# A change to a kernel

A Trainium2 kernel in raw Bass. Each change is traced through the code before it is run; then its result is given, and at the end why.

## The inputs

From the reference program:

~~~python
D_MODEL = 1024
BATCH = 1
SEQ = 512
DEPTH = 1
DEC_BATCH = 8
DEC_SEQ = 8
PAST_LEN = 2048
PAGE_SIZE = 128
N_HEADS_A = 8
HEAD_DIM_A = 64
ROT_DIM = HEAD_DIM_A // 4
ROPE_THETA = 500000.0
N_HEADS_IDX = 4
IDX_DIM = 64
IDX_W_SCALE = (N_HEADS_IDX * IDX_DIM) ** -0.5
TOPK_MAX = 256
Q_BLOCK = 128
N_HEADS_B = 4
KEY_DIM_B = 128
VAL_DIM_B = 128
CHUNK_B = 16
WIDTH_A = N_HEADS_A * HEAD_DIM_A
WIDTH_B = N_HEADS_B * VAL_DIM_B
KEYW_B = N_HEADS_B * KEY_DIM_B
D_FF = ((8 * D_MODEL // 3 + 127) // 128) * 128
EPS = 1e-6
IN_SIZES = (WIDTH_A, WIDTH_A, WIDTH_A, N_HEADS_IDX * IDX_DIM, IDX_DIM, N_HEADS_IDX, KEYW_B, KEYW_B, WIDTH_B, WIDTH_B, D_MODEL, D_MODEL)
IN_OFFSETS = tuple(int(o) for o in np.cumsum(IN_SIZES)[:-1])
N_IN = int(sum(IN_SIZES))
kernel_name = 'dsa_hgrn2_gated_macaron_step'
~~~

The reference program's inputs, by name, type and shape:

~~~text
x_prompt: float32 [1, 512, 1024]
x_sample: float32 [8, 8, 1024]
cache_k: float32 [1, 160, 128, 8, 64]
cache_v: float32 [1, 160, 128, 8, 64]
cache_idx_k: float32 [1, 160, 128, 64]
state_hgrn: float32 [1, 8, 4, 128, 128]
page_table: int32 [8, 16]
ffn1_norm: float32 [1, 1024]
ffn1_w_gate: float32 [1, 1024, 2816]
ffn1_w_up: float32 [1, 1024, 2816]
ffn1_w_down: float32 [1, 2816, 1024]
mix_norm: float32 [1, 1024]
w_in: float32 [1, 1024, 5956]
q_norm: float32 [1, 64]
k_norm: float32 [1, 64]
hgrn_lb: float32 [2, 512]
hgrn_o_norm: float32 [1, 128]
w_proj_attn: float32 [1, 512, 1024]
w_proj_hgrn: float32 [1, 512, 1024]
w_out: float32 [1, 1024, 1024]
ffn2_norm: float32 [1, 1024]
ffn2_w_gate: float32 [1, 1024, 2816]
ffn2_w_up: float32 [1, 1024, 2816]
ffn2_w_down: float32 [1, 2816, 1024]
~~~

## The kernel

This version passes the check below. Parts that the changes do not touch are left out, as marked.

~~~python
from contextlib import ExitStack
import numpy as np
import concourse.bass as bass
from concourse import mybir
F32 = mybir.dt.float32
F32R = mybir.dt.float32r
BF16 = mybir.dt.bfloat16
I32 = mybir.dt.int32
ALU = mybir.AluOpType
ACT = mybir.ActivationFunctionType
AX_X = mybir.AxisListType.X
P = 128
D = 1024
SEQ = 512
NB, NQ = 8, 8
NS = NB * NQ
T = NS + SEQ
HT = T // 2
PAST, PAGE = 2048, 128
NPG = PAST // PAGE
HA, DH = 8, 64
HI, DI = 4, 64
ROT = DH // 4
HR = ROT // 2
TOPK = 256
TOPK_P = min(TOPK, SEQ // 4)
TOPK_S = min(TOPK, (PAST + NQ) // 4)
HB, KD, VD = 4, 128, 128
# ... lines 29 to 36 left out
NT = 1 + SEQ // P
TILE_AT = [0] + [NS + P * i for i in range(SEQ // P)]
IDX_SCALE = float((HI * DI) ** -0.5)
UNIT = 16 * P
# ... lines 41 to 47 stand in the diff
    units = []
    def ffn(f):
        gate, up, down = f"ffn{f}_w_gate", f"ffn{f}_w_up", f"ffn{f}_w_down"
# ... lines 51 to 63 left out
    for i, (at, n) in enumerate(TOKEN_COLS):
# ... lines 65 to 82 left out
TOKEN_COLS = [(OIQ, 256), (OIK, DI + HI), (OK_, 256), (OK_ + 256, 256), (OQ, 256), (OV, 256),
              (OQ + 256, 256), (OV + 256, 256)]
NTOK = len(TOKEN_COLS)
# ... lines 86 to 92 left out
C_ID, C_ONE = 0, P
C_COS = C_ONE + P
C_SIN = C_COS + NT * HR
C_OWN = C_SIN + NT * HR
# ... lines 97 to 101 left out
C_END = C_ROW + 2
PG16 = NB * NPG // 8
PG4 = NB * NPG // 4
LEVELS = [0, 1, 2, 4, 8, 16, 32, 64]
# ... lines 106 to 118 left out
    for at in (0, NS):
# ... lines 120 to 138 left out
def build(nc, w, out):
    units = weight_units(w)
    U = len(units)
    at_unit = {(kind, i): u for u, (kind, i, _, _) in enumerate(units)}
# ... lines 143 to 145 left out
    with ExitStack() as ctx:
# ... lines 147 to 159 left out
        ps = ctx.enter_context(nc.psum_tensor("ps", [P, 8, 512], F32))
        flat = ps[:, :, :].rearrange("p b n -> p (b n)")
        cst, _ = sb("cst", [P, C_END])
        lmask, _ = sb("lmask", [P, len(LEVELS) * P], I32)
        gains, _ = sb("gains", [P, 3, DC])
        gain_q, _ = sb("gain_q", [P, 2, DH])
        bound, _ = sb("bound", [P, 2, HB])
        gain_o, _ = sb("gain_o", [P, 1])
        lbs, _ = sb("lbs", [P, 2, HB])
        page_row, _ = sb("page_row", [P, PG16], I32)
        kv_row, _ = sb("kv_row", [P, PG4], I32)
        rows_b, _ = sb("rows_b", [P, 4 * P], BF16)
        ident_b, _ = sb("ident_b", [P, P], BF16)
        n_at = place[0]
        n_hi, _ = sb("n_hi", [P, DC, T], F32R)
        n_lo, _ = sb("n_lo", [P, DC, T], F32R)
        raw_at = place[0]
        raw, _ = sb("raw", [P, NRAW, UNIT])
        w_lo, _ = sb("w_lo", [P, NRAW, UNIT], F32R, at=raw_at)
        w_hi, _ = sb("w_hi", [P, NW, UNIT], F32R)
        small, _ = sb("small", [P, 96])
        stat, _ = sb("stat", [P, 24])
        eps_col = small[:, 63:64]
        rms, _ = sb("rms", [P, T])
        rms_tok, _ = sb("rms_tok", [P, 2, NT])
        x_at = place[0]
        xT, _ = sb("xT", [P, DC, T])
        qT, e = sb("qT", [P, 4, T], at=x_at)
        kT, _ = sb("kT", [P, 4, T], at=e)
# ... lines 189 to 196 left out
        yout, _ = sb("yout", [P, NT, D], at=e)
        xin, _ = sb("xin", [P, NT, D], at=free_at)
        stage, e = sb("stage", [P, 2, NT, 256], at=free_at)
# ... lines 200 to 204 left out
        bias_p, e = sb("bias_p", [P, 128 + 256 + 384 + 512], BF16, at=bias_p_at)
# ... lines 206 to 230 left out
        g_head, e = sb("g_head", [P, 3, HT], at=e)
        assert e <= mix_at + 75008
        v_own, e = sb("v_own", [NS, 2, NB, VD], at=bias_at - 4 * (256 + 384 + 512))
# ... lines 234 to 237 left out
        GATES_AT = (6, 0, 2, 4)
# ... lines 239 to 246 left out
        g_ring, _ = sb("g_ring", [P, 2, 2 * T], at=v_at)
        g_last, _ = sb("g_last", [P, 2 * T], at=a_end)
# ... lines 249 to 254 left out
        listed, _ = sb("listed", [P, TOPK_S], at=e)
        prob_p, e = sb("prob_p", [P, 2, SEQ], at=kpT_at)
# ... lines 257 to 272 left out
        gates, e = sb("gates", [P, 8, 2, T], at=e)
# ... lines 274 to 277 left out
        assert e <= free_at + 41472
        ident = cst[:, C_ID:C_ID + P]
# ... lines 280 to 294 stand in the diff
            return g_last[:, :] if n == 7 else g_ring[:, n % 2, :]
# ... lines 296 to 315 left out
        TURNS, TURNS_OF = [], [[] for _ in range(NTOK)]
        for i, (at, n) in enumerate(TOKEN_COLS):
# ... lines 318 to 348 left out
        S = sem
# ... lines 350 to 352 left out
            def link(ins):
                count[0] += 1
                ins.then_inc(chain, 1)
                eng.wait_ge(chain, count[0])
# ... lines 357 to 359 left out
        def cols(t):
            return slice(TILE_AT[t], TILE_AT[t] + rows(t))
# ... lines 362 to 369 left out
        X_IN = (32, 16, 16, 16)
# ... lines 371 to 375 left out
        def _(sp):
            def load_unit(u):
                if u >= NRAW:
                    sp.wait_ge(S("unit_done"), u - NRAW + 1)
                for at, k, n, src in units[u][3]:
                    dst = raw[:, u % NRAW, at:at + k * n].rearrange("p (k n) -> p k n", k=k)
                    sp.dma_start(dst, src).then_inc(S(f"w_landed{u % NRAW}"), 16)
            sp.dma_start(cst[:, 0:C_COS], w["cst"][:, 0:C_COS]).then_inc(S("cst_in"), 16)
            sp.dma_start(xin[0:NS, 0, :], w["x_sample"].rearrange("b q d -> (b q) d")).then_inc(S("quarter_in0"), 16)
            for m in range(4):
                sp.dma_start(xin[:, 1:NT, 256 * m:256 * m + 256], w["x_prompt"][0].rearrange("(t p) d -> p t d", p=P)
                             [:, :, 256 * m:256 * m + 256]).then_inc(S(f"quarter_in{m}"), 16)
# ... lines 388 to 390 left out
            sp.dma_start(cst[:, C_COS:], w["cst"][:, C_COS:]).then_inc(S("small_in"), 16)
# ... lines 392 to 398 left out
            def store_piece(i):
                sp.wait_ge(S("gate_out"), i + 1)
                at = i % 4 * HT
# ... lines 402 to 412 stand in the diff
            pool.memset(eps_col, EPS).then_inc(S("eps_in"), 1)
            done = [0]
            def lows(last):
                while done[0] <= min(last, U - 1):
                    u = done[0]
                    n = units[u][2]
                    pool.wait_ge(S("w_hi_done"), u + 1)
                    for at in range(0, n, 512):
# ... lines 421 to 436 stand in the diff
                pair, n = m // 8, m % 8
# ... lines 438 to 453 left out
            def attention_pages():
                pool.wait_ge(S("o_gated"), HB)
                pool.wait_ge(S("o_sq_used"), HB)
# ... lines 457 to 460 left out
                pool.wait_ge(S("page_rows"), 1)
# ... lines 462 to 481 stand in the diff
                for m in range(K_RING, K_RING + 9):
# ... lines 483 to 485 left out
                for pair in range(1, 4):
# ... lines 487 to 489 left out
                    for n in range(1, 8):
# ... lines 491 to 494 left out
                        if pair == 3 and n == 3:
# ... lines 496 to 508 stand in the diff
                else:
# ... lines 510 to 528 left out
            def feature_scales(g):
                for r in range(3):
                    lows(at_unit["feat", 3 * g + r] + 1)
                    for a in range(2):
# ... lines 533 to 535 left out
                        pool.tensor_tensor(z, z, rms[:, :], ALU.mult).then_inc(S("feat_scaled"), 1)
# ... lines 537 to 540 left out
            def decays(g):
                for L in range(1, len(LEVELS)):
                    for a in range(2):
# ... lines 544 to 547 left out
                            pool.wait_ge(S(f"decayed{a}"), 2 * (7 * g + L - 1))
# ... lines 549 to 556 stand in the diff
            state_load(0)
# ... lines 558 to 567 stand in the diff
        def _(act):
            done = [0]
            def split(last):
                while done[0] <= min(last, U - 1):
                    u = done[0]
                    n = units[u][2]
                    act.wait_ge(S(f"w_landed{u % NRAW}"), landed(u))
                    if u >= NW:
                        act.wait_ge(S("unit_done"), u - NW + 1)
                    act.activation(w_hi[:, u % NW, :n], raw[:, u % NRAW, :n], ACT.Copy).then_inc(S("w_hi_done"), 1)
                    done[0] += 1
            def halved(k, c):
                act.wait_ge(S("x_version"), NORM_BASE[k] + c + 1)
                act.activation(n_hi[:, c, :], xT[:, c, :], ACT.Copy, scale=gains[:, k, c:c + 1]).then_inc(S("n_hi_done"), 1)
# ... lines 582 to 588 left out
            def norm(k):
# ... lines 590 to 592 left out
                act.activation(halves(rms[:, :]), bank_pair(SS_BANK[k]), ACT.Sqrt, scale=1.0 / D,
                               bias=eps_col).then_inc(S("rms_done"), 1)
# ... lines 595 to 627 left out
            def token_major():
# ... lines 629 to 631 left out
                for i in range(2):
                    first, n = i * HI * DI, TOKEN_COLS[i][1]
                    for t in range(NT):
                        ins = act.activation(stage[:, i, t, :n], ps[:, t, first:first + n], ACT.Copy,
                                             scale=rms_tok[:, 1, t:t + 1])
# ... lines 637 to 641 left out
                for i in range(2, NTOK):
# ... lines 643 to 660 left out
                    if i in NORMED:
                        act.wait_ge(S("qk_ss"), NORMED.index(i) + 1)
                        act.activation(small[:, 20:40], small[:, 0:20], ACT.Sqrt, scale=1.0 / DH,
                                       bias=eps_col).then_inc(S("qk_rms"), 1)
# ... lines 665 to 668 left out
            def turn_copies(turns):
                for m in turns:
                    n, dst, _ = TURNS[m]
# ... lines 672 to 676 left out
            def index():
# ... lines 678 to 682 left out
                def prompt(m):
                    width = P * (2 + m // 4)
# ... lines 685 to 715 left out
            def features(g):
# ... lines 717 to 740 left out
                for r in range(3):
# ... lines 742 to 745 left out
                    for a in range(2):
                        act.activation(halves((key, query, out_gate)[r][:, 2 * g + a, :]), bank_pair(4 * ((r + 1) % 2) + 2 * a),
                                       ACT.Copy).then_inc(S("feat_raw"), 1)
                    split(u + 2)
                    shaped(r)
            def gate_out(i):
                n = i // 4
                if i % 4 == 3:
# ... lines 754 to 782 stand in the diff
                    act.activation(k_rows[:, a, 1:NT, :], ps[:, 4 + a, :].rearrange("p (t k) -> p t k", t=4), ACT.Copy)
                    act.activation(k_rows[0:NS, a, 0, :], ps[0:NS, 6 + a, 0:KD], ACT.Copy).then_inc(S("k_rows_done"), 1)
                if g:
# ... lines 786 to 793 stand in the diff
                    act.wait_ge(S("state_done"), 4 * h + 4)
                    act.dma_start(out[5][0, 0, h], state[:, a, 1, :]).then_inc(S(f"state_out{a}"), 16)
                    act.wait_ge(S("o_out"), h + 1)
                    act.activation(query[:, h, :], oT[:, h, :], ACT.Square).then_inc(S("o_sq_done"), 1)
            def output_norm():
                act.wait_ge(S("o_sq_used"), HB)
                act.activation(halves(o_rms[:, :]), bank_pair(0), ACT.Sqrt, scale=1.0 / VD,
                               bias=eps_col).then_inc(S("o_rms_done"), 1)
            def prompt_attention():
                def turned(m):
                    width = P * (1 + m // 4)
                    act.wait_ge(S("pp_turned"), m + 1)
                    if m:
                        act.wait_ge(S("pv_done"), m)
                    act.activation(probT_p[:, :, :, :].rearrange("p e s q -> p e (s q)")[:, :, 0:width],
                                   ps[:, 4:6, 0:width], ACT.Copy).then_inc(S("ppT_done"), 1)
                gate_out(IN_HEADS)
# ... lines 811 to 833 stand in the diff
                            act.wait_ge(S(f"state_s_out{b}"), 32)
# ... lines 835 to 837 left out
            def sample_attention():
                def keys(g):
                    for m in range(4 * g, 4 * g + 4, 2):
# ... lines 841 to 843 left out
                        act.activation(kpT[:, m % KPT, :], ps[:, KP_BANK[m % 2], :], ACT.Copy).then_inc(S("kpT_even"), 1)
                def probabilities(pair):
# ... lines 846 to 848 left out
                    for half in range(2):
                        part = slice(HALF_S * half, HALF_S * half + HALF_S)
                        act.activation(prob[:, part], flat[:, part], ACT.Exp, scale=DH ** -0.5, bias=stat[:, 9:10],
                                       accum_out=stat[:, 10 + half:11 + half]).then_inc(S(f"sp_exp{half}"), 1)
                    act.activation(prob[:, PAST:], ps[:, 6, 0:NS], ACT.Exp, scale=DH ** -0.5, bias=stat[:, 9:10],
                                   accum_out=stat[:, 12:13]).then_inc(S("sp_exp"), 1)
                def turned(pair):
                    for j in (0, 2, 4):
                        act.wait_ge(S("sp_turned"), 5 * pair + j + 1)
# ... lines 858 to 864 stand in the diff
                            ins = act.activation(probT_new[:, :], ps[0:NS, 4, 0:P], ACT.Copy)
# ... lines 866 to 875 left out
            def projections():
# ... lines 877 to 884 stand in the diff
                    split(at_unit["out", g] + 1)
# ... lines 886 to 909 left out
            for m in range(2):
                act.wait_ge(S(f"stored{m}"), 16 * sum(len(stores(v)) for v in range(m, NTOK, 2)))
# ... lines 912 to 919 left out
            for g in range(DC // 2):
                if g == 0:
# ... lines 922 to 930 stand in the diff
            act.dma_start(xT[:, :, :].rearrange("p c t -> p (c t)"), scratch_x).then_inc(S("x_back"), 16)
# ... lines 932 to 937 left out
        def _(dve):
# ... lines 939 to 1053 left out
            def index():
# ... lines 1055 to 1065 left out
                for m in range(12):
                    t, h = 2 + m // 4, m % 4
                    width = P * t
# ... lines 1069 to 1086 left out
                dve.tensor_tensor(score_s[NS:P, HALF_S:], newsc[NS:P, 1, 0:NQ], cst[NS:P, C_NEW:C_NEW + NQ],
# ... lines 1088 to 1091 left out
            searches = [(score_p[:, SCORE_AT[t]:SCORE_AT[t] + P * t], TOPK_P, P) for t in range(2, NT)]
            searches.append((score_s[:, :], TOPK_S, P))
# ... lines 1094 to 1100 stand in the diff
                    if n < k // 8:
                        if taken[0] < 2 * PROMPT_ROUNDS:
# ... lines 1103 to 1115 left out
            def biases():
# ... lines 1117 to 1119 left out
                dve.tensor_scalar(bias_p[:, P:], score_p[:, :], TAKEN, -BIG, ALU.not_equal,
                                  ALU.mult).then_inc(S("prompt_biased"), 1)
# ... lines 1122 to 1139 left out
            def whole_rounds():
                dve.memset(small[:, 82:83], TAKEN)
                link(dve.tensor_scalar(whole[:, :], score_s[:, :], small[:, 81:82], None, ALU.is_lt))
                link(dve.copy_predicated(kept_s[:, :], whole[:, :], small[:, 82:83].to_broadcast([P, HALF_S + NQ])))
            def last_round():
                link(dve.match_replace(kept_s[:, :], small[:, 88:96], kept_s[:, :], TAKEN))
# ... lines 1146 to 1171 left out
            def heads(g):
# ... lines 1173 to 1182 left out
                if g:
                    dve.wait_ge(S("head_read"), 2 * g)
                for L in range(1, len(LEVELS)):
                    for a in range(2):
# ... lines 1187 to 1200 left out
                        if h == 0 and L == 1:
                            take(EARLY)
                        level_out(a, L - 1)
                for a in range(2):
                    h = 2 * g + a
                    dve.wait_ge(S(f"level_done{a}"), 8 * g + 8)
                    dve.wait_ge(S(f"decayed{a}"), 14 * (g + 1))
                    dve.tensor_tensor(q_lev[:, a, :], query[:, h, :], decay[:, h, :], ALU.mult)
# ... lines 1209 to 1214 stand in the diff
                        dve.wait_ge(S("state_added"), 4 * h + i + 1)
                        if i == 1 and g:
# ... lines 1217 to 1224 left out
                        else:
                            dve.tensor_copy(state[:, a, 0, :], ps[:, 2, 0:VD]).then_inc(S("state_done"), 1)
                for a in range(2):
# ... lines 1228 to 1231 left out
                    dve.wait_ge(S("head_read"), h + 1)
# ... lines 1233 to 1247 left out
            def prompt_attention():
                def scaled(m):
                    width = P * (1 + m // 4)
                    st = 8 * (m % 2)
# ... lines 1252 to 1257 left out
                def collect(m):
                    t, hp = 1 + m // 4, m % 4
                    dve.wait_ge(S("pv_done"), m + 1)
                    dve.tensor_copy(aT[:, hp, cols(t)], ps[:, 6, 0:P]).then_inc(S("pa_out"), 1)
                for m in range(STEPS):
                    width = P * (1 + m // 4)
                    st = 8 * (m % 2)
# ... lines 1265 to 1289 stand in the diff
                    if m == 13:
                        dve.wait_ge(S("o_rms_done"), 1)
# ... lines 1292 to 1305 left out
            def sample_attention():
# ... lines 1307 to 1313 left out
                def maxima_of(pair, at, first, banks):
                    dve.wait_ge(S("kp_used"), 8 * pair + 2 * (first + banks))
# ... lines 1316 to 1318 left out
                def maxima(pair):
# ... lines 1320 to 1323 left out
                    dve.tensor_scalar(stat[:, 9:10], stat[:, 8:9], -DH ** -0.5, None, ALU.mult).then_inc(S("sp_max"), 1)
                def inverse(pair):
# ... lines 1326 to 1330 left out
                    link(dve.tensor_reduce(stat[:, 14:15], stat[:, 10:13], AX_X, ALU.add))
                    link(dve.reciprocal(stat[:, 15:16], stat[:, 14:15]))
                def turned(pair):
                    for j in (1, 3):
                        dve.wait_ge(S("sp_turned"), 5 * pair + j + 1)
# ... lines 1336 to 1342 stand in the diff
                    if pair:
                        dve.wait_ge(S("o_rows_turned"), pair)
                    dve.tensor_scalar(o_rows[:, :, :], ps[:, 7, 0:2 * P].rearrange("p (r n) -> p r n", r=2),
                                      stat[:, 15:16], None, ALU.mult).then_inc(S("o_rows_done"), 1)
# ... lines 1347 to 1357 left out
                def a_split(part):
                    dve.wait_ge(S("kp_used"), 32)
                    link(dve.tensor_copy(a_hi[:, :, part], aT[:, :, part]))
                    dve.tensor_tensor(a_lo[:, :, part], aT[:, :, part], a_hi[:, :, part].bitcast(F32),
                                      ALU.subtract).then_inc(S("a_split"), 1)
# ... lines 1363 to 1455 left out
        def _(pe):
# ... lines 1457 to 1633 left out
            def index():
# ... lines 1635 to 1649 left out
                def dots(ph):
                    pe.wait_ge(S("ipT_done"), 4 * ph + 4)
                    if ph:
                        pe.wait_ge(S("rel_done"), 2 * ph)
                    else:
                        pe.wait_ge(S("iq_both"), 16)
                        pe.wait_ge(S("weigh_done"), 1)
                    for i in range(4):
                        for e in range(2):
                            ins = pe.matmul(ps[32 * i:32 * i + 32, 2 + e, :], iq_s[DI * e:DI * e + DI, 4 * (ph % 2) + i, :],
                                            ipT[DI * e:DI * e + DI, (4 * ph + i) % 8, :], start=True, stop=True)
                    ins.then_inc(S("dots_done"), 1)
# ... lines 1662 to 1699 left out
            def features(g):
# ... lines 1701 to 1708 left out
                for r in range(3):
                    u = at_unit["feat", 3 * g + r]
                    hi, lo = unit(u)
                    if r == 0 and g == 0:
                        pe.wait_ge(S("turned_out"), len(TURNS))
                        pe.wait_ge(S("stage_done"), NTOK)
                    if r == 0 and g:
                        pe.wait_ge(S("feat_raw"), 6)
                    if r == 1:
                        pe.wait_ge(S("stage_done"), i + 1)
                    if r == 2:
                        pe.wait_ge(S("feat_raw"), 6 * g + 2)
                    for a in range(2):
                        for k in range(DC):
                            at = k * 256 + a * P
                            for t in range(2):
                                ins = product(ps[:, 4 * ((r + 1) % 2) + 2 * a + t, 0:HT], hi[:, at:at + P], lo[:, at:at + P],
                                              n_hi[:, k, t * HT:(t + 1) * HT], n_lo[:, k, t * HT:(t + 1) * HT],
                                              k == 0, k == DC - 1)
                    ins.then_inc(S("unit_done"), 1)
# ... lines 1729 to 1738 stand in the diff
                                  n_hi[:, k, t * HT:(t + 1) * HT], n_lo[:, k, t * HT:(t + 1) * HT],
                                  k == 0, k == DC - 1)
                if part[-1] == 1:
                    ins.then_inc(S("unit_done" if i % 4 == 3 else "gate_half"), 1)
            def heads(g):
# ... lines 1744 to 1747 left out
                else:
                    pe.wait_ge(S("feat_ready"), 2)
# ... lines 1750 to 1756 stand in the diff
                        if L:
# ... lines 1758 to 1761 left out
                        if LEVELS[L] < NQ:
                            pe.matmul(ps[0:NS, 6 + a, 0:NS], k[:, 0:NS], q[:, 0:NS], start=True, stop=True)
                        for t in range(1, NT):
# ... lines 1765 to 1771 stand in the diff
                    for t in range(NT):
                        dst = ps[0:NS, 6 + a, 0:KD] if t == 0 else ps[:, 4 + a, P * (t - 1):P * t]
                        ins = pe.transpose(dst, k_lev[:, a, cols(t)], ident)
                    ins.then_inc(S("k_turned"), 1)
# ... lines 1776 to 1788 stand in the diff
                            pe.wait_ge(S("state_done"), 4 * h + i - 1)
                        pe.matmul(ps[:, 2 + i % 2, 0:VD], k_rows[:, a, i + 1, :], v[i + 1], start=True,
# ... lines 1791 to 1801 stand in the diff
                        ins = pe.matmul(o_s[:, NQ * b:NQ * b + NQ], state_s[:, a, b, :], q_lev[:, a, NQ * b:NQ * b + NQ],
                                        start=False, stop=b == NB - 1)
                    ins.then_inc(S("o_summed"), 1)
                    pe.wait_ge(S("v_own_done"), h + 1)
                    pe.wait_ge(S("k_rows_done"), 2 * g + 2)
                    if a:
                        pe.wait_ge(S("state_done"), 4 * h + 4)
                    for m in range(2):
                        ins = pe.matmul(ps[:, 2 + m if a else 5 + 2 * m, :], k_rows[0:NS, a, 0, :],
                                        v_own[:, a, 4 * m:4 * m + 4, :], start=True, stop=True)
# ... lines 1812 to 1818 stand in the diff
                        ins = pe.matmul(ps[32 * h:32 * h + 32, t, 0:HT], ones[:, 0:32],
                                        query[:, h, t * HT:(t + 1) * HT], start=True, stop=True)
                    ins.then_inc(S("o_sq_used"), 1)
            def o_spread(h):
# ... lines 1823 to 1825 left out
                for t in range(2):
                    ins = pe.matmul(ps[:, 6 + t, 0:HT], ones[32 * h:32 * h + 1, :],
                                    o_rms[32 * h:32 * h + 1, t * HT:(t + 1) * HT], start=True, stop=True)
                ins.then_inc(S("o_spread"), 1)
            def prompt_attention():
# ... lines 1831 to 1844 stand in the diff
                    pe.wait_ge(S("pp_done"), m + 1)
                    if m:
                        pe.wait_ge(S("ppT_done"), m)
                    for e in range(2):
                        for s in range(t):
                            ins = pe.transpose(ps[:, 4 + e, s * P:(s + 1) * P], prob_p[:, e, s * P:(s + 1) * P], ident)
                    ins.then_inc(S("pp_turned"), 1)
                def values(m):
                    t, hp = 1 + m // 4, m % 4
                    pe.wait_ge(S("ppT_done"), m + 1)
                    if m:
                        pe.wait_ge(S("pa_out"), m)
                    for s in range(t):
                        for e in range(2):
                            ins = pe.matmul(ps[64 * e:64 * e + 64, 6, 0:P], v_tok[:, s, DH * (2 * hp + e):DH * (2 * hp + e + 1)],
                                            probT_p[:, e, s, :], start=s == 0, stop=s == t - 1)
                    ins.then_inc(S("pv_done"), 1)
                pe.wait_ge(S("o_out"), HB)
# ... lines 1863 to 1877 stand in the diff
                values(STEPS - 1)
            def sample_attention():
                pe.wait_ge(S("q_blk_done"), 1)
                pe.wait_ge(S("pa_out"), 16)
                pe.wait_ge(S("gate_out"), 4 * HA)
# ... lines 1883 to 1893 left out
                def dots(pair, n):
                    kc, par, g = n // 2, n % 2, 8 * pair + n
                    if n == 0 and pair:
                        pe.wait_ge(S("sp_exp"), pair)
                        pe.wait_ge(S("sp_exp1"), pair)
                    if par == 0:
                        mine = slice(NS * (kc // 2), NS * (kc // 2) + NS)
                        pe.matmul(ps[:, kc, :], rows_b[mine, pair * P:(pair + 1) * P],
                                  bias_s[mine, 512 * (kc % 2):512 * (kc % 2) + 512],
                                  start=True, stop=False, skip_group_check=True)
                    pe.wait_ge(S("kpT_even"), 2 * g + 2)
                    pe.wait_ge(S("kpT_odd"), 2 * g + 2)
                    for hp in range(4):
                        ins = pe.matmul(ps[32 * hp:32 * hp + 32, kc, :], q_blk[:, pair, hp, par, :],
                                        kpT[:, (4 * g + hp) % KPT, :], start=False, stop=par == 1, skip_group_check=True)
                    ins.then_inc(S("kp_used"), 1)
# ... lines 1910 to 2085 left out
~~~

## The check

Each version is built for the chip and then run in the instruction-level simulator with its race detector on. The run must end, and the outputs must be finite and agree with the reference within bounds. A version can fail by a data race, a semaphore race, a deadlock, NaN or inf, wrong values, a read of memory that it has not written, or a refusal by the build. The simulator fills memory that was never written with NaN and refuses most reads of bytes that still belong to an earlier tile.

## Change 1, to the kernel above

~~~diff
--- before.py
+++ after.py
@@ -41,7 +41,7 @@
 N_IDX = HI * DI + DI + HI
 NRAW, NW = 3, 2
 def gate_quarter(n):
-    return (3, 2, 0, 1)[n // 2]
+    return (n // 2 + 3) % 4
 def weight_units(w):
     def cols(name, rows, at, n):
         return w[name][rows[0]:rows[1], at:at + n].rearrange("(k p) n -> p k n", p=P)
@@ -280,15 +280,28 @@
         ones = cst[:, C_ONE:C_ONE + P]
         scratch_g = nc.dram_tensor("scratch_g", (8, P, 2 * T), F32, kind="Internal").ap()
         scratch_x = nc.dram_tensor("scratch_x", (P, DC * T), F32, kind="Internal").ap()
-        IN_HEADS = 16
-        UNITS_IN_HEADS = IN_HEADS // 4
+        IN_HEADS = 2 * HB
         STEPS = 2 * HA
-        def head_bank(i):
-            return i % 4 if i // 4 % 2 == 0 else (1, 6, 1, 0)[i % 4]
+        NARROW = HA
+        def pieces_of_step(m):
+            if m < NARROW:
+                return [IN_HEADS + 2 + 2 * m, IN_HEADS + 3 + 2 * m]
+            i = IN_HEADS + 2 + NARROW + m
+            return [i] if i < PIECES else []
+        def gate_bank(i):
+            if i < IN_HEADS:
+                return i % 4
+            if i == IN_HEADS:
+                return 6
+            return 3 if i % 2 == 0 and i < IN_HEADS + 2 + 2 * NARROW else 7
+        def score_banks(m):
+            if m < NARROW:
+                return ps[:, 2 * (m % 2), :].rearrange("p (e w) -> p e w", e=2)
+            return ps[:, 2 * (m % 2):2 * (m % 2) + 2, :]
         PIECES = 4 * HA
         def g_piece(i):
             n, at = i // 4, i % 4 * HT
-            return g_head[:, i % 3, :] if i < IN_HEADS else g_out(n)[:, at:at + HT]
+            return g_head[:, i % 3, :] if i < 2 * HB else g_out(n)[:, at:at + HT]
         def g_home(n):
             return scratch_g[2 * gate_quarter(n) + n % 2]
         def g_out(n):
@@ -402,11 +415,11 @@
                 sp.dma_start(g_home(i // 4)[:, at:at + HT], g_piece(i)).then_inc(S(f"head_stored{i % 3}"), 16)
             for u in range(NRAW, U):
                 n = u - NRAW - at_unit["gate", 0]
-                if 0 <= n < UNITS_IN_HEADS:
+                if n in (0, 1):
                     for i in range(4 * n, 4 * n + 3):
                         store_piece(i)
                 load_unit(u)
-                if 0 <= n < UNITS_IN_HEADS:
+                if n in (0, 1):
                     store_piece(4 * n + 3)
         @block.gpsimd
         def _(pool):
@@ -421,16 +434,6 @@
                         part = slice(at, min(at + 512, n))
                         ins = pool.tensor_tensor(w_lo[:, u % NRAW, part], raw[:, u % NRAW, part],
                                                  w_hi[:, u % NW, part].bitcast(F32), ALU.subtract)
-                    ins.then_inc(S("w_lo_done"), 1)
-                    done[0] += 1
-            def low_part(m):
-                u = done[0]
-                if m == 0:
-                    pool.wait_ge(S("w_hi_done"), u + 1)
-                part = slice(512 * m, 512 * m + 512)
-                ins = pool.tensor_tensor(w_lo[:, u % NRAW, part], raw[:, u % NRAW, part], w_hi[:, u % NW, part].bitcast(F32),
-                                         ALU.subtract)
-                if m == 3:
                     ins.then_inc(S("w_lo_done"), 1)
                     done[0] += 1
             def key_group(m):
@@ -462,20 +465,20 @@
                 for m in range(K_RING):
                     key_group(m)
                 value_group(6)
-                for n in range(UNITS_IN_HEADS, 8):
+                for n in range(2, 8):
                     lows(min(at_unit["gate", n] + 2, at_unit["proj", 0]))
                     if n == 6:
-                        pool.wait_ge(S("gate_stored1"), 16)
+                        pool.wait_ge(S("gate_stored1"), 32)
                         value_group(5)
                     if n == 7:
-                        pool.wait_ge(S("gate_stored0"), 32)
+                        pool.wait_ge(S("gate_stored0"), 48)
                         value_group(4)
                     part = g_out(n).rearrange("p (a t) -> p a t", a=2)
                     pool.wait_ge(S("gate_out"), 4 * n + 4)
                     for a in range(2):
                         ins = pool.tensor_tensor(part[:, a, :], part[:, a, :], rms[:, :], ALU.mult)
                     ins.then_inc(S("gate_scaled"), 1)
-                    pool.wait_ge(S("gate_scaled"), n - UNITS_IN_HEADS + 1)
+                    pool.wait_ge(S("gate_scaled"), n - 1)
                     pool.dma_start(g_home(n), g_out(n)).then_inc(S(f"gate_stored{n % 2}"), 16)
                 pool.wait_ge(S("unit_done"), at_unit["gate", 7] + 1)
                 value_group(0)
@@ -496,13 +499,13 @@
                             lows(at_unit["proj", 1])
                 for m in range(24 - LEFT + V_RING, 32):
                     value_group(m)
-                for q in (2, 3):
-                    pool.wait_ge(S(f"quarter_in{q}"), X_IN[q] + 16)
-                    for n in range(2):
-                        for a in range(2):
-                            part = gates[:, GATES_AT[q] + n, a, :]
-                            ins = pool.tensor_tensor(part, part, rms[:, :], ALU.mult)
-                    ins.then_inc(S("gate_scaled"), 1)
+                pool.wait_ge(S("quarter_in3"), X_IN[3] + 16)
+                at = GATES_AT[3]
+                for n in range(2):
+                    for a in range(2):
+                        part = gates[:, at + n, a, :]
+                        ins = pool.tensor_tensor(part, part, rms[:, :], ALU.mult)
+                ins.then_inc(S("gate_scaled"), 1)
             def state_load(h):
                 if h < 2:
                     pool.wait_ge(S("index_done"), 1)
@@ -549,8 +552,6 @@
                         pool.tensor_tensor(first, first, end, ALU.mult).then_inc(S(f"decayed{a}"), 1)
                         pool.wait_ge(S(f"decayed{a}"), 2 * (7 * g + L - 1) + 1)
                         pool.tensor_tensor(right, right, mid, ALU.mult).then_inc(S(f"decayed{a}"), 1)
-                    if 3 <= L <= 6:
-                        low_part(L - 3)
                     if g and L == 2:
                         state_load(2)
                         state_load(3)
@@ -558,10 +559,10 @@
             state_load(1)
             for g in range(2):
                 decays(g)
-                lows(at_unit["gate", 2 * g + 2 if g == 0 else 4])
+                lows(at_unit["gate", g + 1])
                 state_store(2 * g)
                 state_store(2 * g + 1)
-            lows(at_unit["gate", 5])
+            lows(at_unit["gate", 3])
             attention_pages()
             lows(U)
         @block.scalar
@@ -754,29 +755,16 @@
                     act.wait_ge(S("unit_done"), at_unit["gate", n] + 1)
                 else:
                     act.wait_ge(S("gate_half"), 3 * n + i % 4 + 1)
-                if 3 <= i < IN_HEADS:
+                if 3 <= i < 2 * HB:
                     act.wait_ge(S(f"head_stored{i % 3}"), 16 * (i // 3))
-                elif n == 6:
-                    act.wait_ge(S("gate_stored0"), 16)
-                bank = head_bank(i) if i < IN_HEADS else 6 if i == IN_HEADS else 7
+                elif 4 <= n < 7:
+                    act.wait_ge(S(f"gate_stored{n % 2}"), 16 * ((n - 2) // 2))
+                bank = gate_bank(i)
                 act.activation(g_piece(i), ps[:, bank, 0:HT], ACT.Copy).then_inc(S("gate_out"), 1)
                 if i % 4 == 3:
                     split(at_unit["gate", n] + 2)
-            def own_values(h):
-                a, g = h % 2, h // 2
-                if g:
-                    act.wait_ge(S("head_read"), 2 * g)
-                else:
-                    act.wait_ge(S("prompt_biased"), 1)
-                for b in range(NB):
-                    ins = act.activation(v_own[:, a, b, :], stage[0:NS, g, 0, a * VD:(a + 1) * VD], ACT.Copy,
-                                         scale=cst[0:NS, C_OWN + NQ * b:C_OWN + NQ * b + 1])
-                ins.then_inc(S("v_own_done"), 1)
             def heads(g):
-                act.wait_ge(S("stage_done"), NTOK + g + 1)
-                for a in range(2):
-                    own_values(2 * g + a)
-                for i in range(8 * g, 8 * g + 4):
+                for i in range(4 * g, 4 * g + 4):
                     gate_out(i)
                 for a in range(2):
                     act.wait_ge(S("k_turned"), 2 * g + a + 1)
@@ -786,8 +774,6 @@
                     act.dma_start(v_tok[:, :, :], out[3][0, 0].rearrange("(t p) h d -> p t (h d)", p=P)).then_inc(S("v_back"), 16)
                 for a in range(2):
                     h = 2 * g + a
-                    for i in range(8 * g + 4 + 2 * a, 8 * g + 6 + 2 * a):
-                        gate_out(i)
                     act.wait_ge(S("o_summed"), h + 1)
                     act.activation(oT[:, h, NS:T], ps[:, 4 * a, :], ACT.Copy)
                     act.activation(oT[:, h, 0:NS], ps[:, 1 + 5 * a, 0:NS], ACT.Copy).then_inc(S("o_out"), 1)
@@ -811,23 +797,21 @@
                 for m in range(STEPS):
                     width = P * (1 + m // 4)
                     st = 8 * (m % 2)
-                    if IN_HEADS + 1 + m < PIECES:
-                        if IN_HEADS + 1 + m == 28:
-                            act.wait_ge(S("pp_max"), m + 1)
-                        gate_out(IN_HEADS + 1 + m)
                     act.wait_ge(S("pp_max"), m + 1)
                     if m:
                         act.wait_ge(S("pp_turned"), m)
                     for e in range(2):
-                        ins = act.activation(prob_p[:, e, :width], ps[:, 2 * (m % 2) + e, :width], ACT.Exp, scale=DH ** -0.5,
+                        ins = act.activation(prob_p[:, e, :width], score_banks(m)[:, e, :width], ACT.Exp, scale=DH ** -0.5,
                                              bias=stat[:, st + 2 + e:st + 3 + e], accum_out=stat[:, st + 4 + e:st + 5 + e])
                     ins.then_inc(S("pp_exp"), 1)
+                    for i in pieces_of_step(m - 1) if m else [IN_HEADS + 1]:
+                        gate_out(i)
                     if m:
                         turned(m - 1)
                     if m == STEPS - 1:
                         act.wait_ge(S("pp_dots"), STEPS)
                         act.dma_start(v_new[:, :], out[7][0].rearrange("b q h d -> (b q) (h d)")).then_inc(S("v_new_back"), 16)
-                    if m == 8:
+                    if m == 7:
                         act.wait_ge(S("lists_done"), 1)
                         for b in range(2):
                             act.wait_ge(S(f"state_out{b}"), 32)
@@ -858,7 +842,7 @@
                         if j == 0 and pair:
                             act.wait_ge(S("v_used"), 2 * NPG * pair)
                         if j == 0 and pair == 0:
-                            act.wait_ge(S("gate_stored1"), 32)
+                            act.wait_ge(S("gate_stored1"), 48)
                         if j < 4:
                             ins = act.activation(probT[:, j, :, :], ps[:, 4, :].rearrange("p (s r) -> p s r", s=4), ACT.Copy)
                         else:
@@ -877,8 +861,8 @@
                 for g in range(DC // 2):
                     split(at_unit["proj", g] + 1)
                     act.wait_ge(S(f"quarter_in{g}"), X_IN[g] + 16)
-                    if g >= 2:
-                        act.wait_ge(S("gate_scaled"), 8 - UNITS_IN_HEADS + g - 1)
+                    if g == 3:
+                        act.wait_ge(S("gate_scaled"), 7)
                     part = gates[:, GATES_AT[g]:GATES_AT[g] + 2, :, :]
                     act.activation(part, part, ACT.Sigmoid).then_inc(S("gates_done"), 1)
                 for g in range(DC // 2):
@@ -922,9 +906,9 @@
                     act.wait_ge(S("sp_turned"), 20)
                 else:
                     act.wait_ge(S("v_used"), 4 * (25 + g))
-                if g == 2:
+                if g == 3:
                     for m in range(3):
-                        act.wait_ge(S(f"head_stored{m}"), 16 * len(range(m, IN_HEADS, 3)))
+                        act.wait_ge(S(f"head_stored{m}"), 16 * len(range(m, 2 * HB, 3)))
                 at = GATES_AT[g]
                 act.dma_start(gates[:, at:at + 2, :, :].rearrange("p n a t -> p n (a t)"),
                               scratch_g[2 * g:2 * g + 2].rearrange("n p t -> p n t")).then_inc(S(f"quarter_in{g}"), 16)
@@ -1094,7 +1078,7 @@
             PROMPT_ROUNDS = 3 * TOPK_P // 8
             ROUNDS = PROMPT_ROUNDS + TOPK_S // 8
             taken = [0]
-            EARLY = 6
+            EARLY = 5
             def take_half():
                 n, second = divmod(taken[0], 2)
                 for scores, k, r in searches:
@@ -1209,6 +1193,11 @@
                     dve.tensor_tensor(k_lev[:, a, :], key[:, h, :], left[:, a, :], ALU.mult).then_inc(S(f"level_in{a}"), 1)
                     level_out(a, 7)
                 for a in range(2):
+                    v0 = stage[0:NS, g, 0, a * VD:(a + 1) * VD]
+                    dve.tensor_tensor(v_own[:, a, :, :], v0.unsqueeze(1).to_broadcast([NS, NB, VD]),
+                                      cst[0:NS, C_OWN:C_OWN + NS:NQ].unsqueeze(2).to_broadcast([NS, NB, VD]),
+                                      ALU.mult).then_inc(S("v_own_done"), 1)
+                for a in range(2):
                     h = 2 * g + a
                     dec = decay[:, h, :]
                     for i in range(4):
@@ -1265,25 +1254,26 @@
                     dve.wait_ge(S("pp_dots"), m + 1)
                     if m >= 2:
                         dve.wait_ge(S("pp_done"), m - 1)
-                    link(dve.tensor_reduce(stat[:, st:st + 2], ps[:, 2 * (m % 2):2 * (m % 2) + 2, :width], AX_X, ALU.max))
+                    link(dve.tensor_reduce(stat[:, st:st + 2], score_banks(m)[:, :, :width], AX_X, ALU.max))
                     dve.tensor_scalar(stat[:, st + 2:st + 4], stat[:, st:st + 2], -DH ** -0.5, None,
                                       ALU.mult).then_inc(S("pp_max"), 1)
                     if m:
                         scaled(m - 1)
                     if m >= 2:
                         collect(m - 2)
-                    for _ in range(3):
+                    for _ in range(4):
                         if taken[0] < 2 * ROUNDS:
                             take_half()
-                    if m == 7:
+                    if m == 5:
+                        assert taken[0] == 2 * ROUNDS
                         dve.engine_nop().then_inc(S("lists_done"), 1)
-                    if m == 9:
+                    if m == 8:
                         chosen_of_halves()
                         boundary()
+                    if m == 9:
+                        whole_rounds()
+                        last_round()
                     if m == 10:
-                        whole_rounds()
-                    if m == 11:
-                        last_round()
                         sample_biases()
                     if m == 12:
                         sample_queries()
@@ -1336,7 +1326,7 @@
                         if j == 1 and pair:
                             dve.wait_ge(S("v_used"), 2 * NPG * pair)
                         if j == 1 and pair == 0:
-                            dve.wait_ge(S("gate_stored1"), 32)
+                            dve.wait_ge(S("gate_stored1"), 48)
                         dve.tensor_copy(probT[:, j, :, :], ps[:, 5, :].rearrange("p (s r) -> p s r", s=4)).then_inc(S("spT_odd"), 1)
                 def rows_out(pair):
                     dve.wait_ge(S("v_used"), 2 * NPG * (pair + 1))
@@ -1729,10 +1719,10 @@
             def gate_piece(i, part):
                 n, a, t = i // 4, i // 2 % 2, i % 2
                 hi, lo = unit(at_unit["gate", n])
-                head = i < IN_HEADS
-                if part[0] == 0 and not head:
-                    pe.wait_ge(S("gate_out"), i if i > IN_HEADS + 1 else i - 1)
-                bank = head_bank(i) if head else 6 if i == IN_HEADS else 7
+                if part[0] == 0 and i >= 4:
+                    one = i >= IN_HEADS + 2 + 2 * NARROW
+                    pe.wait_ge(S("gate_out"), i - 3 if i < IN_HEADS else i if one else i - 1)
+                bank = gate_bank(i)
                 for k in range(DC // 2 * part[0], DC // 2 * part[-1] + DC // 2):
                     at = k * 256 + a * P
                     ins = product(ps[:, bank, 0:HT], hi[:, at:at + P], lo[:, at:at + P],
@@ -1750,7 +1740,6 @@
                     pe.wait_ge(S("feat_done"), 10)
                     pe.wait_ge(S("o_out"), 2)
                     pe.wait_ge(S("state_s_done"), 2)
-                    pe.wait_ge(S("gate_out"), 8)
                 for L in range(len(LEVELS)):
                     for a in range(2):
                         h = 2 * g + a
@@ -1765,7 +1754,7 @@
                             ins = pe.matmul(ps[:, 4 + a, P * (t - 1):P * t], k[:, cols(t)], q[:, cols(t)],
                                             start=True, stop=True)
                         ins.then_inc(S(f"level_done{a}"), 1)
-                    gate_piece(8 * g + L // 2, (L % 2,))
+                    gate_piece(4 * g + L // 2, (L % 2,))
                 for a in range(2):
                     pe.wait_ge(S(f"level_in{a}"), 8 * g + 8)
                     pe.wait_ge(S(f"level_out{a}"), 8 * g + 8)
@@ -1776,13 +1765,8 @@
                 for a in range(2):
                     h = 2 * g + a
                     o_p, o_s = ps[:, 4 * a, :], ps[:, 1 + 5 * a, 0:NS]
-                    if a:
-                        pe.wait_ge(S("o_out"), 2 * g + 1)
-                    else:
-                        pe.wait_ge(S("gate_out"), 8 * g + 4)
-                    tail = 8 * g + 4 + 2 * a
-                    gate_piece(tail, (0,))
-                    pe.wait_ge(S("k_rows_done"), 2 * g + 2)
+                    pe.wait_ge(S("k_rows_done"), h + 1)
+                    pe.wait_ge(S("gate_out"), 4 * g + 4)
                     v = [stage[0:rows(t), g, t, a * VD:(a + 1) * VD] for t in range(NT)]
                     for i in range(4):
                         if 4 * h + i >= 2:
@@ -1791,11 +1775,9 @@
                                   stop=True).then_inc(S("state_added"), 1)
                         pe.matmul(o_p[:, P * i:P * i + P], v[i + 1], att[:, a, i, :], start=True, stop=i == 0)
                         if i:
-                            gate_piece(*((tail, (1,)), (tail + 1, (0,)), (tail + 1, (1,)))[i - 1])
                             pe.wait_ge(S("state_done"), 4 * h + i)
                             pe.matmul(o_p[:, P * i:P * i + P], state[:, a, (i + 1) % 2, :], q_lev[:, a, cols(i + 1)],
                                       start=False, stop=True).then_inc(S("state_used"), 1)
-                    pe.wait_ge(S("gate_out"), tail + 1 - a)
                     pe.wait_ge(S(f"state_in{a}"), 16 * (g + 1))
                     pe.matmul(o_s, v[0], att_s[:, a, :], start=True, stop=False)
                     for b in range(NB):
@@ -1812,7 +1794,6 @@
                     ins.then_inc(S("head_read"), 1)
             def output_norm():
                 pe.wait_ge(S("o_out"), HB - 1)
-                pe.wait_ge(S("gate_out"), IN_HEADS)
                 for h in range(HB):
                     pe.wait_ge(S("o_sq_done"), h + 1)
                     for t in range(2):
@@ -1831,14 +1812,22 @@
                 def dots(m):
                     t, hp = 1 + m // 4, m % 4
                     width, at = P * t, P * t * (t - 1) // 2
+                    banks = score_banks(m)
                     if m >= 2:
                         pe.wait_ge(S("pp_exp"), m - 1)
-                    for e in range(2):
-                        pe.matmul(ps[:, 2 * (m % 2) + e, :width], ident_b[:, :], bias_p[:, at:at + width], start=True, stop=False)
+                    if m == NARROW + 1:
+                        pe.wait_ge(S("gate_out"), IN_HEADS + 1 + 2 * NARROW)
+                    bias = bias_p[:, at:at + width]
+                    if m < NARROW:
+                        pe.matmul(banks[:, :, :width], ident_b[:, :], bias.unsqueeze(1).to_broadcast([P, 2, width]),
+                                  start=True, stop=False)
+                    else:
+                        for e in range(2):
+                            pe.matmul(banks[:, e, :width], ident_b[:, :], bias, start=True, stop=False)
                     for e in range(2):
                         part = slice(64 * e, 64 * e + 64)
-                        ins = pe.matmul(ps[:, 2 * (m % 2) + e, :width], qT[part, hp, cols(t)], kT[part, hp, NS:NS + width],
-                                        start=False, stop=True)
+                        ins = pe.matmul(banks[:, e, :width], qT[part, hp, cols(t)], kT[part, hp, NS:NS + width],
+                                        start=False, stop=m >= NARROW or e == 1)
                     ins.then_inc(S("pp_dots"), 1)
                 def turn(m):
                     t = 1 + m // 4
@@ -1863,15 +1852,15 @@
                 gate_piece(IN_HEADS, (0, 1))
                 pe.wait_ge(S("prompt_biased"), 1)
                 pe.wait_ge(S("o_rms_done"), 1)
+                dots(0)
                 pe.wait_ge(S("state_s_done"), HB)
-                dots(0)
                 gate_piece(IN_HEADS + 1, (0, 1))
                 pe.wait_ge(S("v_back"), 16)
                 for m in range(STEPS):
                     if m + 1 < STEPS:
                         dots(m + 1)
-                    if IN_HEADS + 2 + m < PIECES:
-                        gate_piece(IN_HEADS + 2 + m, (0, 1))
+                    for i in pieces_of_step(m):
+                        gate_piece(i, (0, 1))
                     if m:
                         values(m - 1)
                     turn(m)
~~~

### Trace

1. Hunks in order.
 - `gate_quarter` becomes `(n // 2 + 3) % 4`.
 - `IN_HEADS` goes from 16 to 8. `pieces_of_step`, `gate_bank` and `score_banks` are new, and `g_piece` splits at 8.
 - sp stores head pieces for gate units 0 and 1 only.
 - pool loses `low_part`, the gate loop runs n=2..7, and only quarter 3 is rescaled later. `lows` targets change.
 - act: new waits in `gate_out`, `own_values` is gone, heads has 4 pieces per g, the softmax step reads `score_banks`, and the `lists_done` wait moves to m=7.
 - act later: `gate_stored1` 48, `gate_scaled` 7, head stores awaited at g=3.
 - dve: `EARLY` 5, `v_own` by `tensor_tensor`, four half takes per step, and an assert at m=5.
 - PE: banks and waits of `gate_piece`, heads waits, the packed `dots`, two pieces per narrow step.

2. Quarter map. n//2 = 0,1,2,3 gives quarters 3,0,1,2, a permutation, so `g_home` gives each n its own DRAM row. Heads now fill n=0,1, which is quarter 3. The late rescale takes `GATES_AT[3]` after `quarter_in3`, and the load awaits `16 * len(range(m, 2 * HB, 3))`, that is 48, 48, 32. Stores 0,3,6 / 1,4,7 / 2,5 supply exactly those.

3. Pool counts. n=2..7 make six `gate_scaled` increments, each followed by `n - 1` = 1..6. The quarter-3 increment is the seventh, and act waits 7. `gate_stored0` gets n=2,4,6 = 48 and `gate_stored1` n=3,5,7 = 48. At n=6 pool waits `gate_stored1` 32 (n=3,5), and at n=7 `gate_stored0` 48. Act writes n=4 after `16 * ((4-2)//2)` = 16, n=5 after 16, n=6 after 32; n=7 goes to `g_last`. Ring reuse is ordered.

4. Head stores. Piece 3 waits `head_stored0` 16, piece 7 `head_stored1` 32. Can sp block? It stores 0..2 before loading gate 3. Its preceding load of gate 2 needs only the unit before gate 0, so the stores proceed.

5. Heads on PE. g=0: pieces 0..3 go to banks 0..3 beside levels in 4..7. g=1: piece 4 waits `gate_out` 1, and heads(1) waits `o_out` 2 and `state_s_done` 2, which free banks 0..3 from the previous tail. Does losing the `o_out` wait at `2 * g + 1` expose a=1? For a=1 the writes are banks 2,3 (state), 4 (`o_p`), 6 (`o_s`), while a=0's unread outputs sit in 0 and 1. Bank 2 at h odd, i=0 waits `state_done` 4h-1, the read of the earlier i=2. Banks 4 and 6 are covered by `k_rows_done`. State products of a=0 in banks 5 and 7 still follow `k_rows_done` 2g+2. All covered.

6. `v_own` on dve. in0 is `[NS, NB, VD]` by broadcast, in1 is columns C_OWN, C_OWN+8, ... , 8 of them, the old scale columns. Both are SBUF starting at partition 0, so the Trainium skill's rule on inputs in different quadrants is met. Two increments per g match PE's `h + 1`. Reuse at g=1 follows dve's `head_read` 2g. Are the V rows written? PE waits `stage_done` in features before the levels, and dve has waited `level_done` 8g+8, so the order passes through PE. The old `prompt_biased` wait protected score bytes from this write. `biases` now shares the dve queue, but its call line is left out.

7. Gate banks in attention. Piece 8 is bank 6, 9 is bank 7, 10..25 alternate 3 and 7, 26..31 use 7. Piece 9 waits 8, piece 10 waits 9, piece 11 waits 10 (piece 9 read), piece 12 waits 11 (piece 10 read), 26 waits 26. Bank 3 goes back to `dots(9)` after `gate_out` 25, covering piece 24. Bank 6 passes to `values(0)` after `ppT_done` 1, behind `gate_out(8)` on act. `dots(0)` now precedes `state_s_done`, but touches only bank 0, freed by `o_rms_done`. `dots(1)` in bank 2 follows `state_s_done`.

8. Deadlock. PE m=0 issues dots(1), then piece 10 (needs 8 read) and 11 (needs 9 read, after exp 0); turn(0) needs dve m=1, fed by dots(1). Middle, m=7: dots(8), pieces 24, 25, turn(7). Act m=8 needs `pp_max` 9 and `pp_turned` 8, both fed, then reads 24 and 25. PE m=8: dots(9) waits `gate_out` 25, met there. The last piece, 31, is issued at m=13, read at act m=14. No cycle. Pool must make gate 4's lows by PE m=3, behind `o_gated` and `page_rows`; their producers are in lines left out.

9. Packed scores. Width is at most 256 for m<8, so bank 0 or 2 holds 2×256 floats. The bias matmul writes `[P, 2, width]` with start=True, at most 512 columns. It clears the bank and sets both halves' bits, and the two start=False products add. Stop falls only on e=1, the same shape as the `o_s` group, where the last sub-range closes. Readers use `[:, :, :width]`. Values agree.

10. Row tiles. `qT[part, ...]` has K=64 at partitions 0 and 64, and both products now go into one bank; formerly e chose the bank. The Trainium skill's PSUM page says that writes from different row tiles of one tiling mode into one bank and quadrant may collide on silicon, and that software must synchronise them. Nothing separates e=0 and e=1 here. The Trainium skill also says that matmuls start and complete in program order. A detector that models row tiles would report a conflict; one that orders TensorE by its queue would not.

11. Selection counts. ROUNDS is 48+32=80, so 160 halves. Four per step over m=0..5 gives 24, as three over m=0..7 did. `EARLY` falls by one in `take`, whose other calls are left out, so the new assert cannot be closed on the page. `lists_done` precedes act m=7, since dve m=5 needs nothing from it. `chosen_of_halves` at m=8 follows all takes if the assert holds.

12. Weights without `low_part`. Feature 5 asks lows up to gate 0; decays(0) is followed by gate 1, decays(1) by gate 2, then gate 3. Act's split at pieces 3 and 7 supplies high parts of gates 2 and 3 before those. Consistent.

13. Weighing. Every printed count, bank hand-over and wait closes. The riskiest new access is the two K=64 products in one bank (step 10), a possible PSUM conflict if the detector knows row tiles. After it come the assert and the hidden place of `biases`. The bank-3 return is closed by `pe.wait_ge(S("gate_out"), IN_HEADS + 1 + 2 * NARROW)`. The forecast is a pass, with the row-tile conflict as the main way to fail.

Verdict before the run: it passes the check (chance of passing: 62 in 100).

### Result

The version failed with a data race.

~~~text
PsumBankConflict: PSUM bank conflict (core 0): PE WRITE(ps) and the earlier PE WRITE(ps) both use PSUM bank 0, partitions 0-31, and nothing orders them: the earlier instruction is PE instruction #5544 and engine PE is only synchronized with PE instructions through #5518. PSUM collision: two Tensor Engine matmuls from different row tiles (stationary operands at SBUF partitions 0 and 64, tiling mode 64x128) write the same PSUM bank quadrant (partitions 0-127 and 0-127) without ordering. The PE array runs different row tiles of one tiling mode concurrently; on trn2 this is NRT error 1004 (PSUM_COLLISION) at 4 or more fp32 columns per matmul and silently wrong sums at 1-2 columns.
Prior Instruction I-11100 :  PE Matmult out=[dt.float32@ps_set:[[4096, 128], [1, 128]]] in=[dt.float32@kT_71_set+64:[[2304, 64], [1, 128]], dt.float32@qT_70_set+64:[[2304, 64], [1, 128]]] start_tensor_calc=False stop_tensor_calc=False tile_size=(64, 128) tile_position=(0, 0) 
Current Instruction I-11101 :  PE Matmult out=[dt.float32@ps_set+256:[[4096, 128], [1, 128]]] in=[dt.float32@kT_71_set+147520:[[2304, 64], [1, 128]], dt.float32@qT_70_set+147520:[[2304, 64], [1, 128]]] start_tensor_calc=False stop_tensor_calc=True tile_size=(64, 128) tile_position=(64, 0)  update:S[pp_dots]++1
~~~

## Trying a fix

Step 10 found this: I-11100 and I-11101 are the e=0 and e=1 products of `dots(0)`, tile positions (0, 0) and (64, 0), both in bank 0. A completion wait must part them; `k_turned`, finished at HB after the heads, can carry it.

~~~diff
--- before.py
+++ after.py
@@ -1829,4 +1829,7 @@
                         ins = pe.matmul(banks[:, e, :width], qT[part, hp, cols(t)], kT[part, hp, NS:NS + width],
                                         start=False, stop=m >= NARROW or e == 1)
+                        if m < NARROW and e == 0:
+                            ins.then_inc(S("k_turned"), 1)
+                            pe.wait_ge(S("k_turned"), HB + m + 1)
                     ins.then_inc(S("pp_dots"), 1)
                 def turn(m):
~~~

Each narrow e=1 product now waits for its e=0 product. `k_turned` stands at 4 after the heads, so the waits are 5 to 12, and act's waits up to 4 lie behind `k_rows_done`, which PE has awaited. The wait needs only an earlier PE instruction, so no cycle arises. A left-out use of `k_turned` is unlikely to matter. Later gate-bank hand-overs, not yet run, are the larger risk. Chance of passing: 78 in 100.

The patched version passed the check.

The pass confirms that a completion wait between the two narrow products is enough and that the later gate-bank hand-overs run. The pair is really ordered, so the patch cures the fault and keeps the packing. It gives up the overlap of those two products in eight steps. The earlier form, `ps[:, 2 * (m % 2) + e, :width]`, would also part them, but takes bank 3 back from the gate pieces. The patched version was not run on a chip.

## Why change 1 failed

The deciding rule is on the PSUM page: different row tiles of one tiling mode must not write one bank and quadrant at the same time, and software has to order them. Queue order on TensorE does not. Before the change, `ps[:, 2 * (m % 2) + e, :width]` gave each row tile its own bank.

A chip would be harmed: the page measured error 1004 at 4 or more fp32 columns, and narrow products have at least 128.

The trace in hindsight. Step 10 reached the fault, then softened the page's statement to "may collide" and left the result to whether a detector "models row tiles". Step 13 ranked it as a mere risk beneath a pass.

The unchecked assumption was that program order on TensorE might excuse the pair. The PSUM page gives the collision as measured between two TensorE writes. The TensorE page has row tiles run concurrently, with starts about 4 ns apart, so finishing in order does not keep the writes apart. The kernel already showed the care needed: `index` writes `ps[32 * i:32 * i + 32, 2 + e, :]`, one bank for each e.

Step 9 closed the packing on has_written bits and values alone. The passing run bears out its values once the two products are ordered.

To carry over. When a change packs two matmul outputs into one quadrant of one PSUM bank, compare the start partitions of their SBUF operands: products of one tiling mode whose contractions lie in different row tiles, such as those at partitions 0 and 64 here, need separate banks or quadrants, operands moved to one row tile, or explicit ordering, since issue order on TensorE does not protect them.
